# A change to a kernel

A Trainium2 kernel in raw Bass for eight cores. Each change is traced through the code before it is run; then its result is given, and at the end why.

## The inputs

From the reference program:

~~~python
D_MODEL = 1024
BATCH = 1
SEQ = 256
DEPTH = 4
DEC_BATCH = 1
DEC_SEQ = 512
PAST_LEN = 128
N_MIXERS = 3
N_A = (DEPTH + 2) // 3
N_B = (DEPTH + 1) // 3
N_C = DEPTH // 3
W_TOK = D_MODEL
N_MEM = 256
MEM_HEADS = 4
MEM_HEAD_DIM = 64
W_MEM = MEM_HEADS * MEM_HEAD_DIM
W_BRANCH = W_TOK + W_MEM
CONV_WIDTH = 31
RWKV_HEAD = 64
RWKV_HEADS = W_TOK // RWKV_HEAD
RANK_W = 64
RANK_A = 64
P_B = 3 * W_TOK + RANK_W + RANK_A
NA_HEAD_DIM = 64
NA_HEADS = W_TOK // NA_HEAD_DIM
GRID_W = 64
WIN_R = 8
WIN_C = 16
IN_A = 2 * W_TOK + W_MEM + W_BRANCH
IN_B = P_B + W_MEM + W_BRANCH
IN_C = 3 * W_TOK + W_MEM + W_BRANCH
RMS_EPS = 1e-6
LN_EPS = 1e-5
GN_EPS = 64e-5
DECAY_SCALE = math.exp(-0.5)
NEG_INF = -1e30
kernel_name = "hybrid_conv_rwkv7_natten_encoder"
_drawn_inputs = setup_inputs
def setup_inputs(seed: int = 0) -> dict:
    key = jax.random.key(seed)
    ks = jax.random.split(key, 32)
    f32 = jnp.float32
    def nrm(k, shape, scale):
        return jax.random.normal(k, shape, f32) * scale
    D = D_MODEL
    return {
        "x_prompt": nrm(ks[0], (BATCH, SEQ, D), 1.0),
        "x_sample": nrm(ks[1], (DEC_BATCH, DEC_SEQ, D), 1.0),
        "mem_prompt": nrm(ks[2], (BATCH, N_MEM, D), 1.0),
        "mem_sample": nrm(ks[3], (DEC_BATCH, N_MEM, D), 1.0),
        "pre_norm": 1.0 + nrm(ks[4], (DEPTH, D), 0.02),
        "post_norm": 1.0 + nrm(ks[5], (DEPTH, D), 0.02),
        "mem_norm": 1.0 + nrm(ks[6], (DEPTH, D), 0.02),
        "w_mem_kv": nrm(ks[7], (DEPTH, D, 2 * W_MEM), D ** -0.5),
        "a_w_in": nrm(ks[8], (N_A, D, IN_A), D ** -0.5),
        "a_conv_w": nrm(ks[9], (N_A, CONV_WIDTH, W_TOK), CONV_WIDTH ** -0.5),
        "a_conv_b": nrm(ks[10], (N_A, W_TOK), 0.02),
        "a_ln_g": 1.0 + nrm(ks[11], (N_A, W_TOK), 0.02),
        "a_ln_b": nrm(ks[12], (N_A, W_TOK), 0.02),
        "a_w_out": nrm(ks[13], (N_A, W_BRANCH, D), W_BRANCH ** -0.5),
        "b_w_in": nrm(ks[14], (N_B, D, IN_B), D ** -0.5),
        "b_mu": jax.random.uniform(ks[15], (N_B, 2, P_B), f32),
        "b_w0": nrm(ks[16], (N_B, 2, W_TOK), 0.5),
        "b_w_up": nrm(ks[17], (N_B, 2, RANK_W, W_TOK), 0.5 * RANK_W ** -0.5),
        "b_a0": nrm(ks[18], (N_B, 2, W_TOK), 0.3),
        "b_a_up": nrm(ks[19], (N_B, 2, RANK_A, W_TOK), 0.5 * RANK_A ** -0.5),
        "b_k_k": 0.85 + nrm(ks[20], (N_B, W_TOK), 0.05),
        "b_k_a": 1.0 + nrm(ks[21], (N_B, W_TOK), 0.05),
        "b_r_k": nrm(ks[22], (N_B, RWKV_HEADS, RWKV_HEAD), 0.1),
        "b_ln_g": 1.0 + nrm(ks[23], (N_B, W_TOK), 0.02),
        "b_ln_b": nrm(ks[24], (N_B, W_TOK), 0.02),
        "b_w_out": nrm(ks[25], (N_B, W_BRANCH, D), W_BRANCH ** -0.5),
        "c_w_in": nrm(ks[26], (N_C, D, IN_C), D ** -0.5),
        "c_rpb": nrm(ks[27], (N_C, NA_HEADS, 2 * WIN_R - 1, 2 * WIN_C - 1), 0.1),
        "c_w_out": nrm(ks[28], (N_C, W_BRANCH, D), W_BRANCH ** -0.5),
    }
def setup_inputs(seed=0):
    import zlib
    import numpy as np
    out = dict(_drawn_inputs(seed))
    spreads = {}
    factors = {'mem_norm': 8.0,
     'b_k_k': 21.907,
     'b_ln_g': 3.752,
     'b_ln_b': 7.703,
     'a_ln_g': 3.343,
     'a_ln_b': 4.075,
     'c_rpb': 8.0}
    for name, (base, spread) in spreads.items():
        noise = np.random.default_rng([zlib.crc32(name.encode()), seed]).standard_normal(out[name].shape)
        drawn = base * np.exp(spread * noise) if base else spread * noise
        out[name] = __import__('jax').numpy.asarray(drawn.astype(out[name].dtype))
    for name, factor in factors.items():
        out[name] = (out[name] * factor).astype(out[name].dtype)
    return out
~~~

## The kernel

This version passes the check below. Parts that the changes do not touch are left out, as marked.

~~~python
import math
from contextlib import ExitStack
import concourse.bass as bass
import numpy as np
from concourse import mybir
F32 = mybir.dt.float32
F32R = mybir.dt.float32r
ACT = mybir.ActivationFunctionType
ALU = mybir.AluOpType
AX_X = mybir.AxisListType.X
P = 128
D = 1024
KD = D // P
KB = (D + 256) // P
PART_LAYERS = (1, 2)
PART, REST = KD, KB - KD
N = 512
MEM = 256
TAPS = 31
HALO = TAPS // 2
CONV_TAPS = ((19, 12, 0), (15, 4, 12))
PE_TAPS = max(t[2] for t in CONV_TAPS)
# ... lines 23 to 27 left out
GROUP_CORES = (3, 5)
LOCAL_OUT = 104
L = LOCAL_OUT + 2 * HALO
WINDOWS = max(GROUP_CORES)
QT = L // 2
QT_ROWS = (slice(0, 64), slice(64, QT))
KINDS = (0, 1, 2, 0)
LAYERS = len(KINDS)
WIDTH = (N, N, L, L)
ROWS = (P, P, QT, QT)
MEM_UNITS = [2 * w // r for w, r in zip(WIDTH, ROWS)]
MEM_FIRST = [sum(MEM_UNITS[:l]) for l in range(LAYERS + 1)]
# ... lines 40 to 42 left out
C = 64
# ... lines 44 to 49 left out
APAR = TAPS + 3
NEG = -1e30
RING = 4
PLAIN_OUT = 1
# ... lines 54 to 61 stand in the diff
PERIODS = 8 * QUADS + 1
PREPS = 16
PE_PLAN = ({"F2": "p", "T0": "p", "B1": "Kpp", "B2": "Bpp", "B3": "upp", "B4": "pp", "B5": "pp"},
# ... lines 65 to 76 left out
FIRST_GAP = (10, 0, 0, 8)
GATE_GAPS = []
for l, u in enumerate(MEM_UNITS):
# ... lines 80 to 85 stand in the diff
PREPARED = 6
GN_DONE = 3
PAIR_TILES = {0: 2, 1: 3, 2: 3}
BETWEEN = [[("mem", 0)], [("q", 0)], [("mem", 1)], [("q", 1)], [("mem", 2)], [("q", 2)], [("mem", 3)], [("q", 3)]]
TAP_PARTS = (5, 4, 3)
MEAN_BEHIND = 3
# ... lines 92 to 96 left out
def weight_tiles():
# ... lines 98 to 102 left out
    for l, kind in enumerate(KINDS):
        q = [(l, "q", m, 0) for m in range(4)]
        gates = [(l, "gates", g, 0) for g in range(8)]
        behind, late = 8 - GATES_BEHIND[l], 8 - GATES_LATE[l]
# ... lines 107 to 124 left out
class Serial:
    def __init__(self, eng):
        self.eng, self.count = eng, {}
    def go(self, sem, ins):
        ins.then_inc(sem, 1)
        self.count[sem.name] = self.count.get(sem.name, 0) + 1
    def do(self, sem, ins):
        self.go(sem, ins)
        self.settle(sem)
    def settle(self, sem):
        self.eng.wait_ge(sem, self.count[sem.name])
def trunk_kernel(nc, x, mem, w_mem, w_a, w_b, w_c, w_out, gains, a_par, b_par, lora_up, bias,
# ... lines 137 to 141 left out
    with ctx:
        def sem(name):
            return ctx.enter_context(nc.semaphore(name))
        def sb(name, *shape, stack=ctx, dtype=F32):
            return stack.enter_context(nc.sbuf_tensor(name, [P, *shape], dtype))
        ps = ctx.enter_context(nc.psum_tensor("ps", [P, 8, 512], F32))
        xn = sb("xn", KD, N)
# ... lines 149 to 153 left out
        guard = sb("guard", 2)
        ident, ones, bones = square[:, 0, :], square[:, 1, :], square[:, 2, :]
        region = ExitStack()
        xT = sb("xT", KD, N, stack=region)
        sq = sb("sq", 2, N, stack=region)
        rstd = sb("rstd", N, stack=region)
        memr = sb("memr", KD, MEM, stack=region)
        memn = sb("memn", KD, MEM, stack=region)
        loc_x = sb("loc_x", KD, L, stack=region)
        loc_n = sb("loc_n", KD, L, stack=region)
# ... lines 164 to 166 left out
        z_out = sb("z_out", KD, N, stack=region)
# ... lines 168 to 171 left out
        mq = sb("mq", 2, N, stack=region)
# ... lines 173 to 180 left out
        z_pad = sb("z_pad", 2, N + 2 * HALO, stack=conv)
        z_tap = sb("z_tap", TAP_RING, N, stack=conv)
        z_pool = sb("z_pool", 2, N, stack=conv)
        diag = sb("diag", 2, PE_TAPS, P, stack=conv)
# ... lines 185 to 233 left out
        sq_ready, sq_used, guarded, log_taken, root, kept_rows, scaled, normed, picked = (sem(n) for n in
# ... lines 235 to 239 left out
        glu_done, conv_done, diag_done, conv_ps = (sem(n) for n in ("glu_done", "conv_done", "diag_done", "conv_ps"))
        conv_taps = [sem("conv_even"), sem("conv_odd")]
        tap_ready, tap_added, pool_sum = sem("tap_ready"), sem("tap_added"), sem("pool_sum")
        mean_done, centred, lsq_ready, lsq_used, l_log, l_root, l_scaled, l_silu, l_gated = (sem(n) for n in
# ... lines 244 to 254 left out
            ("c_r", "c_rt", "c_u", "c_ut", "c_s", "c_st", "c_y", "c_yt", "c_aged"))
        g_mean, g_centred, g_sq, g_var, eps_in, g_log, g_root, g_done = (sem(n) for n in
            ("g_mean", "g_centred", "g_sq", "g_var", "eps_in", "g_log", "g_root", "g_done"))
# ... lines 258 to 271 stand in the diff
        def out_norm(l):
            return 2 * l + 2
        def branch(k):
# ... lines 275 to 285 left out
        LEVEL_BANK, CHAIN_BANK, TURN_BANK, Y_AT = (2, 5), (3, 6), (4, 7), 3 * C
# ... lines 287 to 291 left out
        def _(sp):
            quarter = [slice(KD // QUARTERS * n, KD // QUARTERS * (n + 1)) for n in range(QUARTERS)]
            for n, blocks in enumerate(quarter):
                sp.dma_start(xT[:, blocks, :], x[:, blocks, :]).then_inc(x_in[n], 16)
# ... lines 296 to 301 left out
            def source(l, name, i, s):
                kind = KINDS[l]
                body, first = {0: (w_a, 28 * (l // 3)), 1: (w_b, 0), 2: (w_c, 0)}[kind]
# ... lines 305 to 308 left out
                src, at = {"mem": (w_mem, 4 * l + at), "out": (w_out, 8 * l + at), "part": (w_out, 8 * l + at)}.get(
                    name, (body, first + at))
                return src[at] if name == "out" else src[at][:, 0:KD * P]
            def before(l, name, i, s):
                kind = KINDS[l]
# ... lines 314 to 317 left out
                if name == "gates" and i == 0 and kind == 1:
                    sp.wait_ge(normed, 8 * in_norm(l) + 8)
                    sp.dma_start(spill, xT[:, :, :]).then_inc(x_spilled, 16)
# ... lines 321 to 323 left out
            def after(l, name, i, s):
                kind = KINDS[l]
                if (l, name, i, s) == (0, "pairs", 1, 1):
                    sp.dma_start(keep[:, :], valid).then_inc(keep_in, 16)
                if name == "pairs" and s == 2 and kind == 1:
                    if i:
                        sp.wait_ge(up_done, 4 * i)
                    else:
                        sp.wait_ge(gated[0], MEM_FIRST[l + 1])
                        sp.wait_ge(x_spilled, 48)
                        for dst, src in ((bpar[:, :], b_par), (reset[:, :], scan_c), (mask[:, :, :], scan_window),
                                         (level[:, :, :, :], level_c)):
                            sp.dma_start(dst, src).then_inc(bpar_in, 16)
                    sp.dma_start(up[:, :, :], lora_up[i]).then_inc(up_in, 16)
                if name == "pairs" and s == 2 and kind == 2:
                    if i:
                        sp.wait_ge(bm_ready, i)
                    for rows in QT_ROWS:
                        sp.dma_start(na_bias[rows, :, :, :].rearrange("p t h k -> p (t h k)"), bias[i][rows]).then_inc(bias_in, 16)
                if name == "pairs" and (i, s) == (0, 1) and kind == 2:
                    for rows in QT_ROWS:
                        sp.dma_start(na_mask[rows, :, :], na_window[rows]).then_inc(mask_in, 16)
                if name == "rest" and i == 1 and kind == 1:
                    sp.wait_ge(g_done, 8 * GN_DONE)
                    sp.dma_start(xT[:, :, :], spill).then_inc(x_back, 16)
                    sp.dma_start(memr[:, :, :], spill_mem).then_inc(mem_back, 16)
                    sp.dma_start(mk_mv[:, 0, :, :], spill_kv).then_inc(kv_back, 16)
                    sp.dma_start(keep[:, :], valid).then_inc(keep_in, 16)
                    sp.dma_start(keep_here[:, :], here).then_inc(keep_in, 16)
# ... lines 353 to 370 left out
        def _(pe):
# ... lines 372 to 390 left out
                def fill(n):
                    for _ in range(n):
                        next(steps, None)
                return fill
            def value_steps(l, i):
# ... lines 396 to 398 left out
                for c in range(4):
                    for k in range(KD):
                        ins = mm(ps[:, n % 2, c * P:(c + 1) * P], xn[:, k, c * P:(c + 1) * P], ring[:, n % RING, k * P:(k + 1) * P],
                                 start=k == 0, stop=k == KD - 1)
                        if k == KD - 1 and c == 3:
                            ins.then_inc(cols_done, 1)
# ... lines 405 to 409 left out
            def out_tile(l, i):
# ... lines 411 to 413 left out
                if n not in split_no:
                    pe.wait_ge(ring_in[n % RING], 16 * (n // RING + 1))
                    for k in range(KB):
                        if i == 0 and branch(k) < KD:
                            pe.wait_ge(l_gated, 8 * (l // 3) + branch(k) + 1)
                        ins = mm(dst, ring[:, n % RING, k * P:(k + 1) * P], br[:, branch(k), 0:w], start=k == 0, stop=k == KB - 1)
                    ins.then_inc(cols_done, 1)
# ... lines 421 to 423 left out
                for part, (a, b, ready) in enumerate(((w_hi, br_hi, hi_br), (w_hi, br_lo, lo_br), (w_lo, br_hi, None))):
                    if ready is None:
                        pe.wait_ge(lo_w, j + 1)
                    for k in range(KB):
                        if j == 0 and ready is not None:
                            pe.wait_ge(ready, k + 1)
                        ins = mm(dst, a[:, j % 2, k * P:(k + 1) * P], b[:, branch(k), 0:w],
                                 start=part == k == 0, stop=part == 2 and k == KB - 1)
                ins.then_inc(cols_done, 1)
            def part_steps(l, done):
                w = WIDTH[l]
                for i in range(8):
                    n = num[l, "part", i, 0]
                    for k in range(PART):
# ... lines 438 to 442 left out
                        ins = mm(ps[:, n % 2, 0:w], ring[:, n % RING, k * P:(k + 1) * P], br[:, branch(k), 0:w],
                                 start=k == 0, stop=k == PART - 1)
                        if k == PART - 1:
                            ins.then_inc(cols_done, 1)
                        yield
            def rest_tile(l, i):
# ... lines 449 to 454 left out
                for k in range(REST):
                    at = (t * REST + k) * P
                    ins = mm(ps[:, 2 + t, 0:w], ring[:, n % RING, at:at + P], br[:, branch(PART + k), 0:w],
                             start=k == 0, stop=k == REST - 1)
                ins.then_inc(rest_done if t < 3 else cols_done, 1)
            def sum_steps(q, w):
                if q:
                    pe.wait_ge(log_taken, q)
                for k in range(KD):
                    pe.wait_ge(sq_ready, 8 * q + k + 1)
                    mm(ps[:, 6, 0:w], ones, sq[:, k % 2, 0:w], start=k == 0, stop=k == KD - 1).then_inc(sq_used, 1)
# ... lines 466 to 469 left out
            def memory_steps(l):
                for i in range(2):
                    yield from project_steps(l, "mem", i, 0, memn, MEM, None if i else (mem_scaled, l))
                for i in range(2, 4):
# ... lines 474 to 476 left out
                    for c in range(2):
                        for k in range(KD):
                            ins = mm(ps[:, n % 2, c * P:(c + 1) * P], memn[:, k, c * P:(c + 1) * P],
                                     ring[:, n % RING, k * P:(k + 1) * P], start=k == 0, stop=k == KD - 1)
                            if k == KD - 1 and c == 1:
                                ins.then_inc(cols_done, 1)
                            if k % 2 == 1:
                                yield
# ... lines 485 to 491 stand in the diff
                    s_mm(u).then_inc(sc_done[a], 1)
# ... lines 493 to 502 stand in the diff
                        for c in range(chunks):
                            at = (h * chunks + c) * P
                            ins = nc.tensor.transpose(turned(h, c), exps[0:rows, u % 2, at:at + P], ident[0:rows, 0:rows])
                    ins.then_inc(tp_done[a], 1)
                    fill(gaps[2 * u + 1])
                    pe.wait_ge(pt_done[a], first + u + 1)
                    v_ready(u)
                    if u and not a:
                        pe.wait_ge(gated[a], first + u)
                    for h in range(2):
                        for c in range(chunks):
                            at = (h * chunks + c) * rows
                            ins = mm(ps[64 * h:64 * h + 64, 5, AV_AT:AV_AT + rows], v_of(u, h, c),
                                     probs_t[:, at:at + rows], start=c == 0, stop=c == chunks - 1)
                    ins.then_inc(av_done[a], 1)
            pe.wait_ge(const_in, 48)
            sum_squares(in_norm(0), N)
            sum_squares(mem_norm, MEM)
            for l in range(LAYERS):
                kind, w, rows = KINDS[l], WIDTH[l], ROWS[l]
                src = x_of(l)[1]
                if kind == 2:
# ... lines 525 to 531 stand in the diff
                if kind == 0:
                    la = l // 3
                    def taps(i):
                        pe_taps = CONV_TAPS[la][2]
                        if not pe_taps:
                            return
                        pe.wait_ge(glu_done, 9 * la + i + 2)
                        pe.wait_ge(diag_done, diag_before[la] + (i + 1) * pe_taps)
                        if i >= 2:
# ... lines 541 to 553 stand in the diff
                                memory_tiles(KD)
                            else:
                                project(l, "q", m, 0, src, w)
                    for i in range(8):
                        for s in range(2):
                            project(l, "pairs", i, s, src, w, (normed, in_norm(l)) if i == s == l == 0 else None)
                        if i:
                            taps(i - 1)
                        if l == 0:
# ... lines 563 to 605 stand in the diff
                        i, t = u // 2, u % 2
                        pe.wait_ge(cols_taken, num[l, "pairs", i, 0] + 1)
                        for h in range(2):
                            r = slice(64 * h, 64 * h + 64)
                            ins = mm(ps[0:QT, score_bank(u) + h, 0:N], na_q[r, i % 2, t * QT:(t + 1) * QT], na_k[r, i % 2, :],
                                     start=True, stop=True)
                        return ins
                    def na_steps():
                        for i in range(2, 8):
                            yield from project_steps(l, "pairs", i, 1, xn, N)
                            yield from value_steps(l, i)
                            yield from project_steps(l, "pairs", i, 0, loc_n, L)
                        yield from part_steps(l, lambda p: pe.wait_ge(gated[1], 4 * p + 4))
# ... lines 619 to 624 left out
                elif kind == 1:
# ... lines 626 to 631 left out
                    def lora_up(k):
# ... lines 633 to 635 left out
                        for b in range(2):
                            r = slice(64 * b, 64 * b + 64)
                            mm(outs_[b], up[r, d, :], tw[r, d, :], start=True, stop=True).then_inc(up_done, 1)
                    def key_norm(k):
                        pe.wait_ge(kk_sq, k + 1)
                        out = turn_bank(0, (kk_max, k + 1))
                        mm(out, bones, tmp[:, :], start=True, stop=True).then_inc(kk_ss, 1)
                    def bonus_sum(k):
                        pe.wait_ge(bon_in, k + 1)
                        out = turn_bank(1, (bon_done, k + 1))
                        mm(out, bones, bon[:, :], start=True, stop=True).then_inc(bon_ps, 1)
                    def group_mean(p):
                        pe.wait_ge(c_yt, 4 * p + 4)
                        out = turn_bank(1, (g_centred, p + 1))
                        mm(out, bones, ysum[:, p % 2, :], start=True, stop=True).then_inc(g_mean, 1)
                    def group_var(p):
                        pe.wait_ge(g_sq, p + 1)
                        out = turn_bank(1, (g_log, p + 1))
                        mm(out, bones, g_tmp[:, :], start=True, stop=True).then_inc(g_var, 1)
                    def period(g, gap):
# ... lines 656 to 660 left out
                        def heads(out, lhs, rhs_, **kw):
                            for b in range(2):
                                r = slice(64 * b, 64 * b + 64)
                                ins = mm(out[r], lhs[r], rhs_[r], **kw)
                            return ins
                        def each(d, at, lhs, rhs_, sem_):
                            for c in range(QUAD):
                                ins = heads(ps[:, LEVEL_BANK[d], at + c * C:at + (c + 1) * C], lhs[:, c, :], rhs_[:, c, :],
                                            start=True, stop=True)
                            ins.then_inc(sem_, 1)
                        def tokens(rows, d, c):
                            first = quad_at(d, qn) + c * C
                            return rows[:, p % 2, d, first:first + C]
                        def past(rows, d, c):
                            first = quad_at(d, qh) + c * C
                            return rows[:, ph % 3, d, first:first + C]
                        def pairs(out, d, rows):
                            for c in range(QUAD):
                                first = quad_at(d, qn) + c * C
                                ins = heads(out[:, c * P:(c + 1) * P].rearrange("p (x t) -> p x t", x=2),
                                            tokens(rows, d, c), ar[:, p % 3, d, :, first:first + C], start=True, stop=True)
                            ins.then_inc(q_pairs, 1)
# ... lines 683 to 871 left out
        def _(act):
# ... lines 873 to 905 left out
            def taker(takes):
                count, at = [0], [0]
                def after(n):
                    count[0] += n
                    while at[0] < len(takes) and takes[at[0]][0] <= count[0]:
                        takes[at[0]][1]()
                        at[0] += 1
                return after
            def attention_units(a, first, n, rows, src, turned, after, gaps):
                keys = 512 if a else 256
                def exp(u):
                    act.wait_ge(sc_max[a], first + u + 1)
                    for h in range(2):
                        a_.do(ex_done[a], f(exps[0:rows, u % 2, h * keys:(h + 1) * keys], src(u, h), ACT.Exp,
                                            bias=stat[0:rows, u % 2, h:h + 1], accum_out=stat[0:rows, u % 2, 2 + h:3 + h]))
                exp(0)
                for u in range(n):
                    if u + 1 < n:
                        if u >= 1:
                            act.wait_ge(tp_done[a], first + u)
                        exp(u + 1)
                    after(gaps[2 * u])
                    act.wait_ge(tp_done[a], first + u + 1)
                    if u >= 1:
                        act.wait_ge(av_done[a], first + u)
                    dst, from_ = turned
                    a_.do(pt_done[a], f(dst, from_, ACT.Copy))
                    after(gaps[2 * u + 1])
            act.wait_ge(guarded, 2)
            squares(in_norm(0), xT, N, lambda k: act.wait_ge(x_in[k * QUARTERS // KD], 16))
            mean_root(in_norm(0), N)
            squares(mem_norm, memr, MEM, lambda k: act.wait_ge(mem_in[k * QUARTERS // KD], 16))
            mean_root(mem_norm, MEM)
            for l in range(LAYERS):
                kind, w, rows = KINDS[l], WIDTH[l], ROWS[l]
# ... lines 941 to 958 left out
                if kind == 0:
                    la = l // 3
                    first_tap, count, pe_taps = CONV_TAPS[la]
                    act.wait_ge(apar_in, 16 * (la + 1))
                    def tap_products(i, which):
                        act.wait_ge(glu_done, 9 * la + i + 2)
                        for n in which:
                            at, c = taps_before[la] + i * count + n, first_tap + n
                            old = i * count + n - TAP_RING
                            if old >= 0:
                                act.wait_ge(tap_added, adds_before[la] + old // count * (count - 1) + max(old % count, 1))
                            a_.go(tap_ready, f(z_tap[:, at % TAP_RING, 0:w], z_pad[:, i % 2, c:c + w], ACT.Copy,
                                               scale=apar[:, i * APAR + c:i * APAR + c + 1]))
                    for i in range(8):
                        if i >= 2 and pe_taps:
                            act.wait_ge(conv_ps, conv_ps_before[la] + i - 1)
# ... lines 975 to 977 left out
                        act.wait_ge(glu_done, 9 * la + max(i, 1))
# ... lines 979 to 985 left out
                        else:
                            one, two, _ = TAP_PARTS
# ... lines 988 to 997 left out
                            if i:
                                tap_products(i - 1, range(one + two, count))
                def take_out(i):
                    return lambda: take(l, "part", i, 0, out_now[:, i, 0:w], ACT.Copy)
                def take_gate(i):
                    return lambda: take(l, "gates", i, 0, br[:, i, 0:w], ACT.Silu)
                fillers = [take_gate(i) for i in range(8 - GATES_BEHIND[l])]
# ... lines 1005 to 1034 stand in the diff
                        take_pair(p, 0)()
                    after = taker([(NA_STEPS * (p - 2) + KD * (n + 1), take_pair(p, s))
                                   for p in range(2, 8) for n, s in enumerate((1, 2, 0))] +
                                  [(6 * NA_STEPS + KD * (i + 1), take_out(i)) for i in range(8)])
                    attention_units(1, 0, 16, QT, lambda u, h: scores[0:QT, u % 2, h * N:(h + 1) * N],
                                    (probs_t[:, :].rearrange("p (h k) -> p h k", h=2), ps[:, 4:6, 0:4 * QT]), after, NA_GAPS)
                elif kind == 1:
# ... lines 1042 to 1092 left out
                    def period(g, gap):
# ... lines 1094 to 1099 left out
                        def turned(n, dst):
# ... lines 1101 to 1240 left out
        def _(pool):
# ... lines 1242 to 1251 left out
            for l in range(LAYERS):
# ... lines 1253 to 1280 left out
                elif KINDS[l] == 1:
                    pool.wait_ge(gated[0], MEM_FIRST[l + 1])
# ... lines 1283 to 1349 left out
        def _(dve):
            v_ = Serial(dve)
            ve = nc.vector
            stt = ve.scalar_tensor_tensor
            def norm(q, w, k_op, kept=None):
                dve.wait_ge(root, q + 1)
                if kept is not None:
                    v_.do(kept_rows, ve.tensor_tensor(rstd[:, 0:w], rstd[:, 0:w], kept, ALU.mult))
                for k in range(KD):
                    k_op(k)
                v_.settle(normed)
            def scale_by(row, src, dst, w):
                def k_op(k):
# ... lines 1363 to 1375 stand in the diff
                    v_.go(sc_max[a], ve.tensor_reduce(out=stat[0:rows, u % 2, 0:2], in_=src,
                                                      op=ALU.max, axis=AX_X, negate=True))
                def gate_(u):
                    dve.wait_ge(av_done[a], first + u + 1)
# ... lines 1380 to 1385 stand in the diff
                    v_.do(p_inv[a], ve.reciprocal(stat[0:rows, u % 2, 4:6], stat[0:rows, u % 2, 2:4]))
                    v_.go(p_done[a], ve.tensor_tensor(
                        heads(exps, u), heads(exps, u),
# ... lines 1389 to 1397 stand in the diff
                        a, b = max(at, 0), min(at + L, N)
                        part = dst[:, :, a - at:b - at]
                        v_.do(picked, stt(part, src[:, :, a:b], pick_c[:, c:c + 1], part, ALU.mult, ALU.add))
            v_.go(guarded, ve.memset(guard[:, 0:1], RMS_EPS))
            v_.go(guarded, ve.memset(guard[:, 1:2], LN_EPS))
            dve.wait_ge(const_in, 48)
            norm(in_norm(0), N, scale_by(0, xT, xn, N))
            norm(mem_norm, MEM, lambda k: v_.go(normed, ve.tensor_tensor(memr[:, k, :], memr[:, k, :], rstd[:, 0:MEM], ALU.mult)))
            for l in range(LAYERS):
                kind, w, rows = KINDS[l], WIDTH[l], ROWS[l]
                x_now, out_now = x_of(l)
                if kind == 0:
                    la = l // 3
                    dve.wait_ge(apar_in, 16 * (la + 1))
                    own, count, pe_taps = CONV_TAPS[la]
                    v_.do(glu_done, ve.memset(z_pad[:, :, :], 0.0))
                    def add_others(i):
                        dst = z_out[:, i, 0:w]
                        dve.wait_ge(tap_added, adds_before[la] + (i + 1) * (count - 1))
                        last = ve.tensor_tensor(dst, dst, z_pool[:, i % 2, 0:w], ALU.add)
# ... lines 1418 to 1424 stand in the diff
                            return apar[:, i * APAR + c:i * APAR + c + 1]
                        def at(c):
                            return z_pad[:, i % 2, c:c + w]
                        dve.wait_ge(cols_taken, num[l, "pairs", i, 1] + 1)
                        if i >= 2:
                            dve.wait_ge(tap_ready, taps_before[la] + (i - 1) * count)
                            if pe_taps:
                                dve.wait_ge(conv_ps, conv_ps_before[la] + i - 1)
                        v_.do(glu_done, ve.tensor_tensor(at(HALO), z_in[:, i % 2, 0:w], z_gate[:, i % 2, 0:w], ALU.mult))
                        dst, even, odd = z_out[:, i, 0:w], ps[:, TAP_BANK, 0:w], ps[:, TAP_BANK + 1, 0:w]
                        last_even = (own - 1) // 2 * 2
                        v_.go(conv_taps[0], ve.tensor_scalar(even, at(0), tap(0), tap(TAPS), ALU.mult, ALU.add))
                        v_.go(conv_taps[1], ve.tensor_scalar(odd, at(1), tap(1), None, ALU.mult))
                        for c in range(2, own):
# ... lines 1439 to 1441 left out
                            v_.go(conv_taps[c % 2], stt(new, at(c), tap(c), old, ALU.mult, ALU.add))
                        v_.settle(conv_taps[0])
                        v_.settle(conv_taps[1])
# ... lines 1445 to 1465 stand in the diff
                        dve.wait_ge(hi_br, k + 1)
                        b = branch(k)
                        v_.go(lo_br, ve.tensor_tensor(br_lo[:, b, :], br[:, b, :], br_hi[:, b, :], ALU.subtract))
                    for k in range(KD):
                        dve.wait_ge(l_silu, 8 * la + k + 1)
                        dst = br[:, k, 0:w]
                        v_.go(l_gated, ve.tensor_tensor(dst, dst, z_out[:, k, 0:w], ALU.mult))
# ... lines 1473 to 1475 left out
                elif kind == 2:
                    def na_bias_of(u):
                        i, t = u // 2, u % 2
                        dve.wait_ge(bm_ready, i + 1)
                        return na_bm[0:QT, i % 2, t, :, :]
                    def na_gate(u):
                        i, t = u // 2, u % 2
                        for h in range(2):
                            r = slice(64 * h, 64 * h + 64)
# ... lines 1485 to 1491 stand in the diff
                        one_minus_ka[:, :].unsqueeze(2), bpar[:, 0:8 * BPAR].rearrange("p (k c) -> p k c", c=BPAR)[:, :, KA:KA + 1],
                        -1.0, 1.0, ALU.mult, ALU.add))
                    for d in range(2):
                        dve.wait_ge(lora_shift, d + 1)
                        v_.do(lora_mix, stt(tw[:, d, :], tw[:, d, :], bpar[:, 8 * BPAR + d:8 * BPAR + d + 1],
                                            lora[:, 1:1 + N], ALU.mult, ALU.add))
# ... lines 1498 to 1537 left out
                    def keys(k):
# ... lines 1539 to 1748 left out
    at = np.arange(L) + c * LOCAL_OUT - HALO
# ... lines 1750 to 1755 left out
    bias = rpb.reshape(8, 2, 15, 31)[:, :, dr, dc].reshape(8, 2, 2, QT, N).transpose(0, 3, 2, 1, 4)
# ... lines 1757 to 1771 left out
        rows = np.concatenate([a["a_conv_w"][j], a["a_conv_b"][j:j + 1], a["a_ln_g"][j:j + 1], a["a_ln_b"][j:j + 1]], 0)
# ... lines 1773 to 1775 left out
    rows = [mu[d, n * D:(n + 1) * D] for d in range(2) for n in range(3)]
    rows += [a["b_w0"][0, 0], a["b_w0"][0, 1], a["b_a0"][0, 0], a["b_a0"][0, 1], a["b_k_k"][0], a["b_k_a"][0],
             a["b_r_k"][0].reshape(-1), a["b_ln_g"][0], a["b_ln_b"][0]]
    rows = np.stack(rows).reshape(BPAR, KD, P).transpose(2, 1, 0).reshape(P, -1)
# ... lines 1780 to 1812 left out
~~~

## The check

Each version is built for the chip and then run in the instruction-level simulator with its race detector on. The run must end, and the outputs must be finite and agree with the reference within bounds. A version can fail by a data race, a semaphore race, a deadlock, NaN or inf, wrong values, a read of memory that it has not written, or a refusal by the build. The simulator fills memory that was never written with NaN and refuses most reads of bytes that still belong to an earlier tile.

## Change 1, to the kernel above

~~~diff
--- before.py
+++ after.py
@@ -54,8 +54,8 @@
 AV_AT = 384
 def share(total, parts):
     return [total * (n + 1) // parts - total * n // parts for n in range(parts)]
-GATES_AHEAD = (3, 0, 2, 4)
-GATES_WITHIN = (1, 0, 0, 2)
+GATES_AHEAD = (3, 0, 2, 0)
+GATES_WITHIN = (1, 0, 0, 0)
 GATES_BEHIND = (0, 4, 0, 0)
 GATES_LATE = (0, 3, 0, 0)
 BEHIND_STEPS = share((GATES_BEHIND[1] - GATES_LATE[1] + 3) * KD, 8)
@@ -80,6 +80,7 @@
     steps = (8 - GATES_AHEAD[l] - GATES_WITHIN[l] - GATES_BEHIND[l] + 4 * (l == 0)) * KD - FIRST_GAP[l]
     first, *others = share(steps, 2 * u)
     GATE_GAPS.append([first + FIRST_GAP[l]] + others)
+GATE_GAPS[3] = [2 * KD, 2 * KD, 2 * KD, KD, KD, KD, KD, 0]
 NA_STEPS = 3 * KD
 NA_GAPS = [5] * 12 + [6] * 12 + [10] * 4 + [9] * 4
 LAST_STEPS = (8, 14)
@@ -258,14 +259,18 @@
         hi_w, lo_w, hi_br, lo_br = (sem(n) for n in ("hi_w", "lo_w", "hi_br", "lo_br"))
         part_added, rest_done = sem("part_added"), sem("rest_done")
         block = ctx.enter_context(nc.Block())
-        def conv_bank(i):
-            return 3 if i % 2 == 0 else 7
+        def conv_bank(la, i):
+            return (3, 6)[la] if i % 2 == 0 else 7
         taps_before = [8 * sum(t[1] for t in CONV_TAPS[:la]) for la in range(2)]
         adds_before = [8 * sum(t[1] - 1 for t in CONV_TAPS[:la]) for la in range(2)]
         conv_ps_before = [8 * sum(t[2] > 0 for t in CONV_TAPS[:la]) for la in range(2)]
         diag_before = [8 * sum(t[2] for t in CONV_TAPS[:la]) for la in range(2)]
         def score_bank(u):
             return 2 if u % 2 == 0 else 6
+        def mem_scores_at(l, u):
+            return ps[0:ROWS[l], score_bank(u):score_bank(u) + 2, 0:MEM]
+        def mean_bank(l):
+            return 5 if l == 3 else 2
         mem_norm = 1
         def in_norm(l):
             return 2 * l + 1 if l else 0
@@ -485,7 +490,7 @@
             def memory(l):
                 for _ in memory_steps(l):
                     pass
-            def attention_units(a, first, n, rows, s_mm, turned, v_ready, v_of, fill, gaps):
+            def attention_units(a, first, n, rows, s_mm, turned, v_ready, v_of, fill, gaps, between=lambda u: None, turn_ready=lambda u: None):
                 def score(u):
                     if u >= 2:
                         pe.wait_ge(ex_done[a], (first + u - 1) * 2)
@@ -493,10 +498,16 @@
                 chunks = 4 if a else 2
                 score(0)
                 for u in range(n):
-                    if u + 1 < n:
-                        score(u + 1)
-                    fill(gaps[2 * u])
+                    if between(u):
+                        fill(gaps[2 * u])
+                        if u + 1 < n:
+                            score(u + 1)
+                    else:
+                        if u + 1 < n:
+                            score(u + 1)
+                        fill(gaps[2 * u])
                     pe.wait_ge(p_done[a], first + u + 1)
+                    turn_ready(u)
                     if a and u:
                         pe.wait_ge(gated[a], u * 2)
                     for h in range(2):
@@ -525,7 +536,7 @@
                     for p in range(2):
                         project(l, "pairs", p, 1, xn, N, None if p else (normed, in_norm(l)))
                         values(l, p)
-                    pe.wait_ge(picked, 2 * (WINDOWS + 1))
+                    pe.wait_ge(picked, WINDOWS + 1)
                 if l:
                     for i in range(4):
                         project(l, "q", i, 0, src, w, None if i or kind == 2 else (normed, in_norm(l)))
@@ -541,13 +552,13 @@
                             pe.wait_ge(conv_done, 8 * la + i - 1)
                         for n in range(pe_taps):
                             at = TAPS - pe_taps + n
-                            ins = mm(ps[:, conv_bank(i), 0:w], diag[:, i % 2, n, :], z_pad[:, i % 2, at:at + w],
+                            ins = mm(ps[:, conv_bank(la, i), 0:w], diag[:, i % 2, n, :], z_pad[:, i % 2, at:at + w],
                                      start=n == 0, stop=n == pe_taps - 1)
                         ins.then_inc(conv_ps, 1)
                     memory_tiles = filler(memory_steps(0))
                     def mean_of(k):
                         pe.wait_ge(conv_done, 8 * la + k + 1)
-                        return mm(ps[:, 2, 0:w], ones, z_out[:, k, 0:w], start=k == 0, stop=k == KD - 1)
+                        return mm(ps[:, mean_bank(l), 0:w], ones, z_out[:, k, 0:w], start=k == 0, stop=k == KD - 1)
                     def between(i):
                         for name, m in BETWEEN[i]:
                             if name == "mem":
@@ -563,43 +574,74 @@
                             between(i)
                             if i >= MEAN_BEHIND:
                                 mean_of(i - MEAN_BEHIND)
-                    taps(7)
+                    if l == 0:
+                        taps(7)
+                def spread_steps():
+                    for k in range(KD):
+                        pe.wait_ge(lsq_ready, 8 * la + k + 1)
+                        mm(ps[:, 4, 0:w], ones, sq[:, k % 2, 0:w], start=k == 0, stop=k == KD - 1).then_inc(lsq_used, 1)
+                        yield
+                def mean_steps():
+                    for k in range(KD):
+                        ins = mean_of(k)
+                        if k == KD - 1:
+                            ins.then_inc(mean_done, 1)
+                        yield
                 def gate_steps(which):
                     for i in which:
                         yield from project_steps(l, "gates", i, 0, src, w)
                 def attention_filler():
+                    if l == 3:
+                        yield from gate_steps(range(2))
+                        yield from mean_steps()
+                        yield from gate_steps(range(2, 3))
+                        yield from spread_steps()
+                        yield from gate_steps(range(3, 8))
+                        return
                     yield from gate_steps(range(8 - GATES_BEHIND[l]))
                     if l == 0:
                         yield from memory_steps(1)
                 fill = filler(attention_filler())
                 fill(GATES_AHEAD[l] * KD)
-                if kind == 0:
-                    for k in range(0 if l else 8 - MEAN_BEHIND, KD):
+                if l == 0:
+                    for k in range(8 - MEAN_BEHIND, KD):
                         ins = mean_of(k)
                     ins.then_inc(mean_done, 1)
                     fill(GATES_WITHIN[l] * KD)
-                    for k in range(KD):
-                        pe.wait_ge(lsq_ready, 8 * la + k + 1)
-                        mm(ps[:, 4, 0:w], ones, sq[:, k % 2, 0:w], start=k == 0, stop=k == KD - 1).then_inc(lsq_used, 1)
+                    for _ in spread_steps():
+                        pass
                 pe.wait_ge(cols_taken, num[l, "q", 3, 0] + 1)
                 pe.wait_ge(cols_taken, num[l, "mem", 3, 0] + 1)
                 if l == 2:
                     pe.wait_ge(kv_back, 16)
                 mk, mv = memory_of(l)
                 tiles = w // rows
+                def last_taps(u):
+                    if u == 0:
+                        taps(7)
+                    return u == 0
                 def mem_scores(u):
                     hp, t = u // tiles, u % tiles
+                    if l == 3 and u == 1:
+                        pe.wait_ge(conv_done, 8 * la + 8)
                     for h in range(2):
                         r = slice(64 * h, 64 * h + 64)
-                        ins = mm(ps[0:rows, score_bank(u) + h, 0:MEM], mq[r, hp, t * rows:(t + 1) * rows], mk[r, hp, :],
+                        ins = mm(mem_scores_at(l, u)[:, h, :], mq[r, hp, t * rows:(t + 1) * rows], mk[r, hp, :],
                                  start=True, stop=True)
                     return ins
                 def mem_v(u, h, c):
                     hp = u // tiles
                     return mv[:, c, (2 * hp + h) * 64:(2 * hp + h + 1) * 64]
+                def mem_turned(h, c):
+                    return ps[:, 4, (2 * h + c) * rows:(2 * h + c + 1) * rows]
+                def mem_turn_ready(u):
+                    if l == 3 and u == 1:
+                        pe.wait_ge(l_log, la + 1)
+                def mem_v_ready(u):
+                    if l == 3 and u == 0:
+                        pe.wait_ge(centred, 8 * la + 8)
                 attention_units(0, MEM_FIRST[l], MEM_UNITS[l], rows, mem_scores,
-                                lambda h, c: ps[:, 4, (2 * h + c) * rows:(2 * h + c + 1) * rows],
-                                lambda u: None, mem_v, fill, GATE_GAPS[l])
+                                mem_turned, mem_v_ready, mem_v, fill, GATE_GAPS[l], last_taps if l == 3 else lambda u: None, mem_turn_ready)
                 pe.wait_ge(gated[0], MEM_FIRST[l + 1])
                 if kind == 2:
                     def na_scores(u):
@@ -1005,30 +1047,36 @@
                 if l == 0:
                     fillers += [take_memory(1, i) for i in range(4)]
                 after = taker([(KD * (i + 1), t) for i, t in enumerate(fillers)])
-                if l == 0:
-                    tap_products(7, range(count))
-                elif kind == 0:
-                    after(2 * KD)
-                    tap_products(7, range(count))
-                    after(-2 * KD)
-                after(GATES_AHEAD[l] * KD)
-                if kind == 0:
+                def spread_squares():
                     for k in range(KD):
                         act.wait_ge(centred, 8 * la + k + 1)
                         if k >= 2:
                             act.wait_ge(lsq_used, 8 * la + k - 1)
                         a_.do(lsq_ready, f(sq[:, k % 2, 0:w], z_out[:, k, 0:w], ACT.Square))
-                    after(GATES_WITHIN[l] * KD)
+                def spread_root():
                     act.wait_ge(lsq_used, 8 * (la + 1))
                     a_.do(l_log, f(rstd[:, 0:w], ps[:, 4, 0:w], ACT.Ln, scale=1.0 / D, bias=guard[:, 1:2]))
                     a_.do(l_root, f(rstd[:, 0:w], rstd[:, 0:w], ACT.Exp, scale=-0.5))
+                def swish():
                     for k in range(KD):
                         act.wait_ge(l_scaled, 8 * la + k + 1)
                         b = k * APAR + TAPS
                         a_.do(l_silu, f(z_out[:, k, 0:w], z_out[:, k, 0:w], ACT.Silu, scale=apar[:, b + 1:b + 2],
                                         bias=apar[:, b + 2:b + 3]))
+                if kind == 0:
+                    tap_products(7, range(count))
+                if l == 3:
+                    g0, g1, g2, g3, g4, g5, g6, g7 = fillers
+                    after = taker([(KD, g0), (2 * KD, g1), (4 * KD, g2), (4 * KD, spread_squares), (5 * KD, spread_root), (6 * KD, g3),
+                                   (7 * KD, g4), (8 * KD, g5), (9 * KD, g6), (9 * KD, swish), (10 * KD, g7)])
+                after(GATES_AHEAD[l] * KD)
+                if l == 0:
+                    spread_squares()
+                    after(GATES_WITHIN[l] * KD)
+                    spread_root()
+                    swish()
                 attention_units(0, MEM_FIRST[l], MEM_UNITS[l], rows,
-                                lambda u, h: ps[0:rows, score_bank(u) + h, 0:MEM],
+                                lambda u, h: mem_scores_at(l, u)[:, h, :],
                                 (probs_t[:, 0:4 * rows], ps[:, 4, 0:4 * rows]), after, GATE_GAPS[l])
                 if kind == 2:
                     for p in range(2):
@@ -1363,13 +1411,13 @@
                     v_.go(normed, stt(dst[:, k, 0:w], src[:, k, 0:w], gain[:, row * KD + k:row * KD + k + 1],
                                       rstd[:, 0:w], ALU.mult, ALU.mult))
                 return k_op
-            def attention_units(a, first, n, rows, bias_of, gate):
+            def attention_units(a, first, n, rows, scores_of, bias_of, gate, ahead_of=lambda u: None, behind=lambda u: None):
                 keys = 512 if a else 256
                 def heads(buf, u):
                     return buf[0:rows, u % 2, 0:2 * keys].rearrange("p (h k) -> p h k", h=2)
                 def top(u):
                     dve.wait_ge(sc_done[a], first + u + 1)
-                    src = ps[0:rows, score_bank(u):score_bank(u) + 2, 0:keys]
+                    src = scores_of(u)
                     if bias_of:
                         v_.do(sc_biased[a], ve.tensor_tensor(heads(scores, u), src, bias_of(u), ALU.add))
                         src = heads(scores, u)
@@ -1380,6 +1428,7 @@
                     gate(u)
                 top(0)
                 for u in range(n):
+                    ahead_of(u)
                     if u + 1 < n:
                         top(u + 1)
                     dve.wait_ge(ex_done[a], (first + u + 1) * 2)
@@ -1389,9 +1438,10 @@
                         stat[0:rows, u % 2, 4:6].unsqueeze(2).to_broadcast([rows, 2, keys]), ALU.mult))
                     if u:
                         gate_(u - 1)
+                    behind(u)
                 gate_(n - 1)
             def pick_window():
-                for src, dst in ((xT, loc_x), (xn, loc_n)):
+                for src, dst in ((xn, loc_n), (xT, loc_x)):
                     v_.do(picked, ve.memset(dst[:, :, :], 0.0))
                     for c in range(WINDOWS):
                         at = c * LOCAL_OUT - HALO
@@ -1418,7 +1468,7 @@
                         if pe_taps:
                             v_.do(pool_sum, last)
                             dve.wait_ge(conv_ps, conv_ps_before[la] + i + 1)
-                            last = ve.tensor_tensor(dst, dst, ps[:, conv_bank(i), 0:w], ALU.add)
+                            last = ve.tensor_tensor(dst, dst, ps[:, conv_bank(la, i), 0:w], ALU.add)
                         v_.do(conv_done, last)
                     for i in range(8):
                         def tap(c):
@@ -1445,21 +1495,31 @@
                         v_.do(conv_taps[0], ve.tensor_tensor(dst, dst, odd, ALU.add))
                         if i:
                             add_others(i - 1)
-                    add_others(7)
-                    dve.wait_ge(mean_done, la + 1)
-                    for k in range(KD):
-                        v = z_out[:, k, 0:w]
-                        v_.do(centred, stt(v, ps[:, 2, 0:w], -1.0 / D, v, ALU.mult, ALU.add))
-                    dve.wait_ge(l_root, la + 1)
-                    for k in range(KD):
-                        v_.go(l_scaled, ve.tensor_tensor(z_out[:, k, 0:w], z_out[:, k, 0:w], rstd[:, 0:w], ALU.mult))
+                    def centre_all():
+                        dve.wait_ge(mean_done, la + 1)
+                        for k in range(KD):
+                            v = z_out[:, k, 0:w]
+                            v_.do(centred, stt(v, ps[:, mean_bank(l), 0:w], -1.0 / D, v, ALU.mult, ALU.add))
+                    def scale_all():
+                        dve.wait_ge(l_root, la + 1)
+                        for k in range(KD):
+                            v_.go(l_scaled, ve.tensor_tensor(z_out[:, k, 0:w], z_out[:, k, 0:w], rstd[:, 0:w], ALU.mult))
+                    if l == 0:
+                        add_others(7)
+                        centre_all()
+                        scale_all()
                 dve.wait_ge(cols_taken, num[l, "q", 3, 0] + 1)
                 tiles = w // rows
                 def mem_gate(u):
                     hp, t = u // tiles, u % tiles
                     dst = br[:, KD + hp, t * rows:(t + 1) * rows]
                     v_.go(gated[0], ve.tensor_tensor(dst, dst, ps[:, 5, AV_AT:AV_AT + rows], ALU.mult))
-                attention_units(0, MEM_FIRST[l], MEM_UNITS[l], rows, None, mem_gate)
+                if l == 3:
+                    attention_units(0, MEM_FIRST[l], MEM_UNITS[l], rows, lambda u: mem_scores_at(l, u), None, mem_gate,
+                                    lambda u: add_others(7) if u == 0 else None,
+                                    lambda u: centre_all() if u == 0 else scale_all() if u == 1 else None)
+                else:
+                    attention_units(0, MEM_FIRST[l], MEM_UNITS[l], rows, lambda u: mem_scores_at(l, u), None, mem_gate)
                 if kind == 0:
                     dve.wait_ge(cols_taken, num[l, "gates", 7, 0] + 1)
                     def low(k):
@@ -1485,7 +1545,7 @@
                             dst = br[r, i, t * QT:(t + 1) * QT]
                             v_.go(gated[1], ve.tensor_tensor(dst, dst, ps[r, 5, AV_AT:AV_AT + QT], ALU.mult))
                     dve.wait_ge(cols_taken, num[l, "gates", 7, 0] + 1)
-                    attention_units(1, 0, 16, QT, na_bias_of, na_gate)
+                    attention_units(1, 0, 16, QT, lambda u: ps[0:QT, score_bank(u):score_bank(u) + 2, 0:N], na_bias_of, na_gate)
                 elif kind == 1:
                     dve.wait_ge(bpar_in, 64)
                     v_.do(lora_mix, ve.tensor_scalar(
~~~

### Trace

**Step 1. Inventory, in diff order.**
- `GATES_AHEAD[3]` 4→0, `GATES_WITHIN[3]` 2→0; `GATE_GAPS[3]` becomes `[16,16,16,8,8,8,8,0]`.
- `conv_bank(la, i)`: layer 3 uses PSUM banks 6/7 in place of 3/7. `mean_bank(3)` = 5. `mem_scores_at` names score banks 2-3 / 6-7.
- PE `attention_units` gains `between` and `turn_ready`.
- The PE wait on `picked` falls to `WINDOWS + 1`.
- In layer 3, taps(7), mean and spread move inside memory attention. New waits use `conv_done`, `l_log` and `centred`.
- ACT: layer 3 gets a taker holding gates, `spread_squares`, `spread_root` and `swish`.
- DVE: `scores_of`, `ahead_of` and `behind` are added, `pick_window` order is swapped, and `add_others(7)`, `centre_all` and `scale_all` move.

**Step 2. Step counts.** Layer 3 has w = 134 and rows = 67, so 4 units, and `MEM_FIRST[3]` = 8+8+4 = 20. The gaps sum to 80. The PE filler yields gates 0-1 (16), mean (8), gate 2 (8), spread (8), gates 3-7 (40), also 80 at KD yields per projection. The ACT thresholds are g0 8, g1 16, g2 32, squares 32, root 40, g3 48, g4 56, g5 64, g6 72, swish 72, g7 80. Each gate threshold equals the PE step that ends its tile, so nothing is left untaken.

**Step 3. Does unit 0 deadlock?** PE issues score(0) into banks 2,3 (`sc_done` 21), then taps(7), which waits `glu_done` 9+9 = 18 and `conv_done` 8+6 = 14. DVE's i=7 trip supplies the first. `add_others(5)` in the i=6 trip supplies the second. PE then runs `fill(16)`, gates 0 and 1, before score(1).
ACT calls exp(1) before `after(gaps[0])`, so neither gate has been taken yet. Two tiles fill the two projection banks, whose former tiles are pairs 7, taken in ACT's earlier loop. A third tile would block, but the third gate comes only after score(1).
Score(1) waits `conv_done` 16. DVE runs `top(0)`, then `add_others(7)`, needing `tap_added` and `conv_ps` 8 for this layer. ACT issues `tap_products(7, range(count))` ahead of exp(0), and PE has issued taps(7). The wait is met, and top(1) and exp(1) follow.

**Step 4. Rest of unit 0.** DVE has `ex_done` 42, gives `p_done` 21, then `centre_all` waits `mean_done` 2. PE transposes into bank 4 and runs `fill(16)`: mean, then gate 2. Gate 2 needs g0 taken, and ACT's `after(16)` has done g0 and g1. ACT copies bank 4 (`pt_done` 21), then `after(16)` runs g2 and `spread_squares`. The squares from k = 2 wait for `lsq_used`, so PE must reach spread. PE passes `pt_done` 21 and `centred` 16, issues AV(0), then score(2) (`ex_done` 42), then spread. No cycle appears.

**Step 5. Units 1 to 3.** In unit 1 DVE's top(2) gets `sc_done` 23. ACT's exp(2) waits `tp_done` 21, then `after(16)` reaches 48: `spread_root` (needs `lsq_used` 16) and g3. PE ran spread and gate 3, then waits `p_done` 22, which DVE gives after `ex_done` 44, and `l_log` 2. ACT sets `l_log` before waiting for `tp_done` 22. DVE gates unit 0 before `scale_all`, so `gated` 21 does not depend on `l_root`.
Unit 2: gate 5 needs g3, taken at 48; gate 6 needs g4, taken at 56. ACT at 72 takes g6, then swish on `l_scaled`, which DVE issued at the end of unit 1. Unit 3: `fill(8)` is gate 7 and ACT at 80 takes it. The last gap is 0. It runs through.

**Step 6. Bank 5: mean against odd taps and AV.** `TAP_BANK`'s value is left out. If the odd accumulator is bank 5, DVE's last read of it is before `conv_done` 16. PE passed that at `if l == 3 and u == 1: pe.wait_ge(conv_done, 8 * la + 8)` before any mean step. AV(0) also has `start` in bank 5, which clears written bits over the bank's quadrants and would collide with DVE's reads. `pe.wait_ge(centred, 8 * la + 8)` puts it after all eight reads, and all mean matmuls precede it.

**Step 7. Bank 4.** Unit 0's transposes follow `p_done` 21, later than DVE's tap work. Spread begins after `pt_done` 21, so ACT's copy is over. Unit 1's transposes would overwrite the spread sum, but `pe.wait_ge(l_log, la + 1)` holds them until Ln completes.

**Step 8. Banks 2, 3, 6, 7.** With the old bank 3, taps(6) could meet score(0). Now even taps use bank 6, so score(0) has 2 and 3 to itself. Score(1) takes 6 and 7 after both conv readers. Taps(0) in bank 6 follows the input norm's Ln through `glu_done`, whose inputs needed `normed` and `root`. A `TAP_BANK` of 5 would clash with bank 6; the unseen line decides that.

**Step 9. SBUF.** Centring rewrites `z_out` after `mean_done`, so PE has read every block. `sq` slots are guarded by `lsq_used`. `rstd` is written only after the layer's norm is long finished. exps[0] is rewritten by exp(2) after `tp_done` 21. Softmax now overlaps the last tap work, so `exps` sharing bytes with `z_pad`, `z_tap` or `diag` would race. The allocation of `exps` is left out.

**Step 10. `picked`.** Each source gives one memset and five picks, six increments. `xn → loc_n` is now first, so PE's 6 covers all of `loc_n`, the operand of q. The second six write `loc_x` on DVE, each settled by `do`. Any other engine's wait on `picked` is left out.

**Step 11. Layers 0 to 2.** Default `between` returns None, so score then fill is kept. Layer 0 keeps bank 2, taps(7), the mean, the spread and the ACT order; the names used in closures are bound before their calls. New operands of DVE and ACT are PSUM reads with at most one PSUM tensor input each, in fp32.

**Step 12. Weighing.** No printed line yields a fault. The riskiest new access is the layer 3 mean in bank 5, closed by the `conv_done` 16 wait before it and the `centred` 16 wait before AV(0). What remains is hidden: `TAP_BANK` and buffer sharing, either of which would show as a data race. The forecast is a pass.

Verdict before the run: it passes the check (chance of passing: 81 in 100).

### Result

The version passed the check. It also gave the right result on a Trainium2 chip.

## Why change 1 passed

A near version failed with a data race:

~~~text
PsumBankConflict: PSUM bank conflict (core 0): PE WRITE(ps) and the earlier PE WRITE(ps) both use PSUM bank 6, partitions 0-31, and nothing orders them: the earlier instruction is PE instruction #8353 and engine PE is only synchronized with PE instructions through #8312. PSUM collision: two Tensor Engine matmuls from different row tiles (stationary operands at SBUF partitions 0 and 64, tiling mode 64x128) write the same PSUM bank quadrant (partitions 0-66 and 0-66) without ordering. The PE array runs different row tiles of one tiling mode concurrently; on trn2 this is NRT error 1004 (PSUM_COLLISION) at 4 or more fp32 columns per matmul and silently wrong sums at 1-2 columns.
[cut]
~~~

From that version to this one (the hunks that bear on the fault; 10 others are left out):

~~~diff
--- before.py
+++ after.py
@@ -260,6 +260,6 @@
         part_added, rest_done = sem("part_added"), sem("rest_done")
         block = ctx.enter_context(nc.Block())
-        def conv_bank(i):
-            return 3 if i % 2 == 0 else 7
+        def conv_bank(la, i):
+            return (3, 6)[la] if i % 2 == 0 else 7
         taps_before = [8 * sum(t[1] for t in CONV_TAPS[:la]) for la in range(2)]
         adds_before = [8 * sum(t[1] - 1 for t in CONV_TAPS[:la]) for la in range(2)]
@@ -269,9 +269,7 @@
             return 2 if u % 2 == 0 else 6
         def mem_scores_at(l, u):
-            if l == 3:
-                return ps[0:ROWS[l], 6 if u % 2 == 0 else 3, :].rearrange("p (h k) -> p h k", h=2)
             return ps[0:ROWS[l], score_bank(u):score_bank(u) + 2, 0:MEM]
-        def spread_bank(l):
-            return 7 if l == 3 else 4
+        def mean_bank(l):
+            return 5 if l == 3 else 2
         mem_norm = 1
         def in_norm(l):
@@ -615,8 +617,12 @@
                 mk, mv = memory_of(l)
                 tiles = w // rows
+                def last_taps(u):
+                    if u == 0:
+                        taps(7)
+                    return u == 0
                 def mem_scores(u):
                     hp, t = u // tiles, u % tiles
                     if l == 3 and u == 1:
-                        pe.wait_ge(conv_done, 8 * la + 7)
+                        pe.wait_ge(conv_done, 8 * la + 8)
                     for h in range(2):
                         r = slice(64 * h, 64 * h + 64)
~~~

The easiest place to break is the pair of memory-score matmuls in layer 3. The head loop uses `r = slice(64 * h, 64 * h + 64)`, so the two heads contract over SBUF partitions 0-63 and 64-127. These are different row tiles of the PE array. Both write output partitions 0-66, and no wait stands between them.

The passing line `return ps[0:ROWS[l], score_bank(u):score_bank(u) + 2, 0:MEM]` gives head h its own bank: 2 and 3 for even units, 6 and 7 for odd ones.

The near version instead put both heads of a layer 3 unit in one bank: `6 if u % 2 == 0 else 3`. Its message reports bank 6, stationary operands at partitions 0 and 64, mode 64x128 and outputs 0-66. Among the printed lines, only the two heads of an even layer 3 unit write outputs 0-66 of bank 6 from those two row tiles. The rule is in the message and in the Trainium skill's PSUM page: different row tiles of one tiling mode must not write one bank quadrant unordered, and PE issue order does not supply that order.

Two banks per unit mean that unit 1 takes banks 6 and 7, which layer 3's taps also use through `return (3, 6)[la] if i % 2 == 0 else 7`. `pe.wait_ge(conv_done, 8 * la + 8)` holds score(1) until count 16, after DVE's last read of both banks. Score(0) uses banks 2 and 3, which layer 3's taps no longer touch.

The trace in hindsight. The forecast was right. Steps 3 and 8 carry most of it: recounted, score(1) waits for `conv_done` 16, and the layer 3 taps sit in banks 6 and 7. Steps 2 to 5 recount correctly: 80 filler steps, 80 in the gaps, first unit 20.

The trace never asked whether the two heads of one score share a bank. Step 1 lists banks "2-3 / 6-7" but does not tie them to row tiles, so the hazard that the near run met was left unexamined.

Steps 6 and 8 leaned on the unprinted `TAP_BANK`, step 9 on unprinted allocations, and step 10 on unprinted `picked` waits. For this version the pass shows that none of them broke the check.

To carry over. When a change repacks PSUM outputs of matmuls whose operands start at partitions 0 and 64, check that two row tiles of one tiling mode never write the same bank quadrant without ordering, and then check who last used each bank newly taken.
